# A change to a kernel

A Trainium2 kernel in Tile for eight cores. Each change is traced through the code before it is run; then its result is given, and at the end why.

## The inputs

From the reference program:

~~~python
D_MODEL = 1024
BATCH = 1
SEQ = 512
DEPTH = 1
CHUNK = 64
D_RNN = 1024
RNN_BLOCKS = 16
RNN_BLOCK_DIM = D_RNN // RNN_BLOCKS
CONV_WIDTH = 4
LRU_C = 8.0
N_HEADS = 16
N_KV_HEADS = 4
HEAD_DIM = 64
D_ATTN = N_HEADS * HEAD_DIM
D_KV = N_KV_HEADS * HEAD_DIM
IDX_HEADS = 8
IDX_DIM = 64
TOPK_MAX = 256
D_FF = 4 * D_MODEL
N_BRANCHES = 2
EPS = 1e-6
SPLITS = (D_RNN, D_RNN, D_ATTN, D_KV, D_KV, IDX_HEADS * IDX_DIM, IDX_DIM, IDX_HEADS, N_BRANCHES * D_MODEL)
D_IN = D_RNN + D_RNN + D_ATTN + D_KV + D_KV + IDX_HEADS * IDX_DIM + IDX_DIM + IDX_HEADS + N_BRANCHES * D_MODEL
kernel_name = "hybrid_rglru_dsa_block"
_drawn_inputs = setup_float32
def setup_float32(seed: int = 0) -> dict:
    key = jax.random.key(0)
    ks = jax.random.split(key, 24)
    f32 = jnp.float32
    def nrm(k, shape, scale):
        return jax.random.normal(k, shape, f32) * scale
    a0 = jax.random.uniform(ks[9], (DEPTH, D_RNN), f32, 0.9, 0.999) ** (1.0 / LRU_C)
    rg_lambda = jnp.log(a0) - jnp.log1p(-a0)
    return {
        "x": nrm(ks[0], (BATCH, SEQ, D_MODEL), 1.0),
        "norm1_w": 1.0 + nrm(ks[1], (DEPTH, D_MODEL), 0.02),
        "w_in": nrm(ks[2], (DEPTH, D_MODEL, D_IN), D_MODEL ** -0.5),
        "conv_w": nrm(ks[3], (DEPTH, CONV_WIDTH, D_RNN), CONV_WIDTH ** -0.5),
        "conv_b": nrm(ks[4], (DEPTH, D_RNN), 0.02),
        "rg_wa": nrm(ks[5], (DEPTH, RNN_BLOCKS, RNN_BLOCK_DIM, RNN_BLOCK_DIM), RNN_BLOCK_DIM ** -0.5),
        "rg_ba": nrm(ks[6], (DEPTH, D_RNN), 0.02),
        "rg_wx": nrm(ks[7], (DEPTH, RNN_BLOCKS, RNN_BLOCK_DIM, RNN_BLOCK_DIM), RNN_BLOCK_DIM ** -0.5),
        "rg_bx": nrm(ks[8], (DEPTH, D_RNN), 0.02),
        "rg_lambda": rg_lambda,
        "q_norm_w": 1.0 + nrm(ks[10], (DEPTH, HEAD_DIM), 0.02),
        "k_norm_w": 1.0 + nrm(ks[11], (DEPTH, HEAD_DIM), 0.02),
        "idx_k_norm_w": 1.0 + nrm(ks[12], (DEPTH, IDX_DIM), 0.02),
        "w_o_rnn": nrm(ks[13], (DEPTH, D_RNN, D_MODEL), D_RNN ** -0.5),
        "w_o_attn": nrm(ks[14], (DEPTH, D_ATTN, D_MODEL), D_ATTN ** -0.5),
        "gate_b": nrm(ks[15], (DEPTH, N_BRANCHES, D_MODEL), 0.02),
        "w_out": nrm(ks[16], (DEPTH, D_MODEL, D_MODEL), D_MODEL ** -0.5),
        "norm2_w": 1.0 + nrm(ks[17], (DEPTH, D_MODEL), 0.02),
        "w_ff_in": nrm(ks[18], (DEPTH, D_MODEL, D_FF), D_MODEL ** -0.5),
        "w_ff_out": nrm(ks[19], (DEPTH, D_FF, D_MODEL), D_FF ** -0.5),
    }
def setup_float32(seed=0):
    import zlib
    import numpy as np
    out = dict(_drawn_inputs(seed))
    spreads = {}
    factors = {'norm1_w': 4.131,
     'rg_ba': 8.0,
     'rg_bx': 8.0,
     'q_norm_w': 8.0,
     'k_norm_w': 8.0,
     'idx_k_norm_w': 7.249,
     'gate_b': 8.0,
     'norm2_w': 9.116}
    for name, (base, spread) in spreads.items():
        noise = np.random.default_rng([zlib.crc32(name.encode()), seed]).standard_normal(out[name].shape)
        drawn = base * np.exp(spread * noise) if base else spread * noise
        out[name] = __import__('jax').numpy.asarray(drawn.astype(out[name].dtype))
    for name, factor in factors.items():
        out[name] = (out[name] * factor).astype(out[name].dtype)
    return out
def setup_inputs():
    return {k: jnp.asarray(v).astype(jnp.bfloat16) for k, v in setup_float32(0).items()}
~~~

## The kernel

This version passes the check below.

~~~python
import ml_dtypes
import numpy as np
import concourse.bass as bass
from concourse import mybir
from concourse.kernels.custom_comms.mesh import (
    tile_mesh_allgather_device, tile_mesh_alltoall_device, tile_mesh_einops_device)
BF = mybir.dt.bfloat16
F32 = mybir.dt.float32
ACT = mybir.ActivationFunctionType
ALU = mybir.AluOpType
AX = mybir.AxisListType
CORES = ("core_a", "core_b", "hbm")
GROUPS = [list(range(8))]
EPS = 1e-6
def input_shard_spec():
    return {
        "x": (None, CORES, None),
        "conv_w": (None, None, CORES),
        "conv_b": (None, CORES),
        "rg_wa": (None, CORES, None, None),
        "rg_ba": (None, CORES),
        "rg_wx": (None, CORES, None, None),
        "rg_bx": (None, CORES),
        "rg_lambda": (None, CORES),
        "gate_b": (None, "core_a", ("core_b", "hbm")),
        "w_ff_in": (None, None, CORES),
        "w_ff_out": (None, CORES, None),
    }
def _constants():
    ident = np.eye(128, dtype=np.float32)
    misc = np.kron(np.eye(16), np.full((4, 4), 1.0 / 1024)).astype(np.float32)
    sel = np.zeros((128, 4, 64), np.float32)
    for rt in range(128):
        for f in range(4):
            sel[rt, f, (rt % 16) * 4 + f] = 1.0
    key = np.arange(512)
    vis = np.zeros((8, 512), np.float32)
    for c in range(8):
        vis[c] = np.where(key < 64 * (c + 1), -key * 1e-20, -1e30)
    return ident.astype(ml_dtypes.bfloat16), misc, vis, sel.reshape(128, 256).astype(ml_dtypes.bfloat16)
def kernel(tc, ins, outs):
    nc = tc.nc
    out = outs[0]
    identb_np, misc_np, vis_np, sel_np = _constants()
    d_identb = nc.inline_tensor(identb_np, name="c_identb")
    d_misc = nc.inline_tensor(misc_np, name="c_misc")
    d_sel = nc.inline_tensor(sel_np, name="c_sel")
    d_vis = nc.inline_tensor(vis_np, name="c_vis")
    w_in = ins["w_in"][0]
    def gather(dst, src, pattern, stream):
        tile_mesh_allgather_device(tc, dst, src, pattern, replica_groups=GROUPS, stream=stream)
    with (
        tc.sbuf_pool(name="cst", bufs=1) as cst,
        tc.sbuf_pool(name="wts", bufs=1) as wts,
        tc.sbuf_pool(name="act", bufs=1) as act,
        tc.sbuf_pool(name="wrk", bufs=2) as wrk,
        tc.psum_pool(name="ps", bufs=1) as psp,
        tc.manual_schedule(engines={mybir.EngineType.PE, mybir.EngineType.Activation, mybir.EngineType.DVE,
                                    mybir.EngineType.SP}),
    ):
        def P(shape, dt=F32, tag="a", bufs=None):
            return psp.tile(shape, dt, name="ps_" + tag, tag=tag, bufs=bufs or {"a": 5, "t": 2, "acc": 1}[tag])
        def ins_of(i):
            return i.ins if hasattr(i, "ins") else i
        def after(i, on, why):
            tc.add_manual_dep(ins_of(i), ins_of(on).name,
                              mybir.DependencyInfo(mybir.DependencyClass.Sync, mybir.DependencyReason.DATA), reason=why)
        def kp(src):
            return src.rearrange("(k p) c -> p k c", p=128)
        xo = act.tile([64, 1024], BF, name="xo", tag="xo")
        nc.sync.dma_start(out=xo[:], in_=ins["x"][0])
        vecA = cst.tile([16, 128], BF, name="vecA")
        nc.vector.memset(vecA[:], 0.0)
        nc.scalar.dma_start(out=vecA[0:8, :], in_=ins["norm1_w"][0].rearrange("(a b) -> a b", b=128))
        identb = cst.tile([128, 128], BF, name="identb")
        nc.sync.dma_start(out=identb[:], in_=d_identb[:])
        nc.scalar.dma_start(out=vecA[8:9, :].rearrange("p (a b) -> p a b", a=2),
                            in_=ins["idx_k_norm_w"][:].unsqueeze(1).to_broadcast([1, 2, 64]))
        w_ik = wts.tile([128, 8, 72], BF, name="w_ik")
        nc.sync.dma_start(out=w_ik[:], in_=kp(w_in[:, 4096:4168]))
        lamc = cst.tile([128, 1], BF, name="lamc")
        nc.scalar.dma_start(out=lamc[:], in_=ins["rg_lambda"][:].rearrange("o (p c) -> p (o c)", c=1))
        w_iq = [wts.tile([128, 8, 256], BF, name=f"w_iq{h}", tag=f"w_iq{h}") for h in range(2)]
        for hf in range(2):
            nc.sync.dma_start(out=w_iq[hf][:], in_=kp(w_in[:, 3584 + hf * 256:3840 + hf * 256]))
        w_kv = wts.tile([128, 8, 512], BF, name="w_kv", tag="s8a")
        nc.sync.dma_start(out=w_kv[:], in_=kp(w_in[:, 3072:3584]))
        vecB = cst.tile([32, 128], BF, name="vecB")
        nc.vector.memset(vecB[:], 0.0)
        q = nc.gpsimd
        q.dma_start(out=vecB[8:12, :], in_=ins["conv_w"][0])
        q.dma_start(out=vecB[12:13, :], in_=ins["conv_b"][:])
        q.dma_start(out=vecB[13:14, :], in_=ins["rg_ba"][:])
        q.dma_start(out=vecB[14:15, :], in_=ins["rg_bx"][:])
        q.dma_start(out=vecB[16:18, :], in_=ins["gate_b"][0].rearrange("o (a b) -> (o a) b", a=2))
        for r0, nm in ((18, "k_norm_w"), (19, "q_norm_w")):
            q.dma_start(out=vecB[r0:r0 + 1, :].rearrange("p (a b) -> p a b", a=2),
                        in_=ins[nm][:].unsqueeze(1).to_broadcast([1, 2, 64]))
        q.dma_start(out=vecB[0:8, :], in_=ins["norm2_w"][0].rearrange("(a b) -> a b", b=128))
        pid = nc.sync.partition_id()
        vis = cst.tile([128, 256], F32, name="vis")
        for hf in range(2):
            nc.sync.dma_start(out=vis[hf * 64:(hf + 1) * 64, :],
                              in_=d_vis[bass.ds(pid, 1), hf * 256:(hf + 1) * 256].to_broadcast([64, 256]))
        bd = []
        for nm in ("rg_wa", "rg_wx"):
            t = wts.tile([128, 128], BF, name="bd_" + nm)
            nc.vector.memset(t[:], 0.0)
            for b in range(2):
                nc.sync.dma_start(out=t[b * 64:(b + 1) * 64, b * 64:(b + 1) * 64], in_=ins[nm][0, b])
            bd.append(t)
        ones = cst.tile([128, 1], F32, name="ones")
        nc.vector.memset(ones[:], 1.0)
        nhalf = cst.tile([128, 8], F32, name="nhalf")
        nc.vector.memset(nhalf[:], -0.5)
        zer = cst.tile([1, 640], BF, name="zer")
        nc.vector.memset(zer[:], 0.0)
        blk = cst.tile([128, 2], F32, name="blk")
        nc.vector.memset(blk[:], 0.0)
        nc.vector.memset(blk[0:64, 0:1], 1.0 / 64)
        nc.vector.memset(blk[64:128, 1:2], 1.0 / 64)
        lst = act.tile([128, 129], F32, name="lst")
        nc.vector.memset(lst[:, 0:1], 3.0e38)
        identf = cst.tile([128, 128], F32, name="identf")
        nc.vector.tensor_copy(identf[:], identb[:])
        foldm = cst.tile([128, 64], F32, name="foldm")
        nc.vector.tensor_tensor(foldm[:], identf[:, 0:64], identf[:, 64:128], ALU.add)
        wps = P([128, 512], tag="acc")
        def warm(n):
            for _ in range(n):
                nc.tensor.matmul(wps[:, 0:128], lhsT=identb[:], rhs=identb[:], start=True, stop=True)
        xps = P([128, 8, 64], BF, tag="t")
        for k in range(8):
            nc.tensor.transpose(xps[:, k, :], xo[:, k * 128:(k + 1) * 128], identb[0:64, 0:64])
        vps = P([128, 16], BF, tag="t")
        nc.tensor.transpose(vps[:], vecA[:], identb[0:16, 0:16])
        warm(16)
        vt = cst.tile([128, 16], F32, name="vt")
        nc.vector.tensor_copy(vt[:], vps[:])
        nw1, iw_n = vt[:, 0:8], vt[:, 8:9]
        o32 = act.tile([128, 8, 64], F32, name="o32", tag="o32")
        oh = act.tile([128, 8, 64], BF, name="oh")
        ol = act.tile([128, 8, 64], BF, name="ol")
        nc.vector.tensor_tensor(o32[:], xps[:], nw1.unsqueeze(2).to_broadcast([128, 8, 64]), ALU.mult)
        nc.vector.tensor_copy(oh[:], o32[:])
        w_ikd = wts.tile([128, 8, 128], BF, name="w_ikd", tag="w_ikd")
        for hf in range(2):
            nc.vector.tensor_copy(w_ikd[:, :, hf * 64:(hf + 1) * 64], w_ik[:, :, 0:64])
        nc.vector.tensor_tensor(ol[:], o32[:], oh[:], ALU.subtract)
        junk = wrk.tile([128, 1024], BF, name="junk", tag="raw")
        sso = act.tile([64, 1], F32, name="sso")
        nc.scalar.activation(junk[0:64, :], xo[:], ACT.Square, accum_out=sso[:])
        st2 = act.tile([64, 2], F32, name="st2")
        nc.vector.tensor_scalar(st2[:, 0:1], sso[:], 1.0 / 1024, EPS, ALU.mult, ALU.add)
        ep2 = act.tile([128, 1], F32, name="ep2")
        nc.vector.tensor_scalar(ep2[0:64, :], st2[:, 0:1], EPS, None, ALU.mult)
        nc.vector.tensor_scalar(ep2[64:128, :], st2[:, 0:1], EPS, None, ALU.mult)
        ikps = P([128, 64])
        for n, (r, k) in enumerate([(r, k) for r in (oh, ol) for k in range(8)]):
            nc.tensor.matmul(ikps[:], lhsT=w_ikd[:, k, :], rhs=r[:, k, :], start=(n == 0), stop=(n == 15))
        warm(4)
        sqk = act.tile([64, 64], F32, name="sqk")
        nc.scalar.activation(sqk[:], ikps[0:64, :], ACT.Square)
        ikw = act.tile([128, 64], F32, name="ikw")
        nc.vector.tensor_scalar(ikw[:], ikps[:], iw_n, None, ALU.mult)
        sps = P([64, 1])
        nc.tensor.matmul(sps[:], lhsT=sqk[:], rhs=blk[0:64, 0:1], start=True, stop=True)
        nc.vector.tensor_tensor(st2[:, 1:2], sps[:], ep2[0:64, :], ALU.add)
        rs2 = act.tile([64, 2], F32, name="rs2")
        nc.gpsimd.tensor_tensor(rs2[:], st2[:], nhalf[0:64, 0:2], ALU.pow)
        sp1 = act.tile([128, 4], F32, name="sp1")
        nc.scalar.activation(sp1[:, 0:1], lamc[:], ACT.Abs)
        nc.scalar.activation(sp1[:, 1:2], sp1[:, 0:1], ACT.Exp, scale=-1.0)
        nc.scalar.activation(sp1[:, 2:3], sp1[:, 1:2], ACT.Ln, bias=1.0)
        iqps = [P([128, 2, 64], tag="t"), P([128, 2, 64])]
        def iq_cols(c):
            for n, (k, r) in enumerate([(k, r) for k in range(8) for r in (oh, ol)]):
                nc.tensor.matmul(iqps[c // 2][:, c % 2, :], lhsT=w_iq[c // 2][:, k, c % 2 * 128:c % 2 * 128 + 128],
                                 rhs=r[:, k, :], start=(n == 0), stop=(n == 15))
        iq_cols(0)
        warm(3)
        rob = [P([128, 64]), P([128, 64])]
        for c in (1, 0):
            nc.tensor.matmul(rob[c][:], lhsT=rs2[:, c:c + 1].to_broadcast([64, 128]), rhs=identf[0:64, 0:64],
                             start=True, stop=True)
        ik32 = act.tile([128, 64], F32, name="ik32")
        nc.vector.tensor_tensor(ik32[:], ikw[:], rob[1][:], ALU.mult)
        iko = act.tile([128, 2, 64], BF, name="iko")
        nc.vector.tensor_copy(iko[:, 0, :], ik32[:])
        e0last = nc.vector.tensor_tensor(iko[:, 1, :], ik32[:], iko[:, 0, :], ALU.subtract)
        ika = act.tile([128, 2, 512], BF, name="ika", tag="ika")
        gather(ika[:], iko[:], "R p a c -> S p a (R c)", "e0")
        robs = act.tile([128, 64], F32, name="robs")
        nc.scalar.copy(robs[:], rob[0][:])
        ho = act.tile([128, 8, 64], BF, name="ho")
        nc.vector.tensor_tensor(ho[:], o32[:], robs[:].unsqueeze(1).to_broadcast([128, 8, 64]), ALU.mult)
        hT = act.tile([128, 8, 512], BF, name="hT", tag="hT")
        gather(hT[:], ho[:], "R p k c -> S p k (R c)", "e0b")
        chain = []
        def wload(t, src, on=None):
            d = nc.sync.dma_start(out=t, in_=src)
            if len(chain) >= 3:
                after(d, chain[-3], "few loads in flight")
            if on is not None:
                after(d, on, "load order")
            chain.append(d)
        def wcol(name, off, n, on=None):
            t = wts.tile([128, 8, n], BF, name=name)
            wload(t[:], kp(w_in[:, bass.ds(pid * n + off, n)]), on)
            return t
        def wrows(name, src, kt, n, pieces, on=None, tag=None):
            t = wts.tile([128, kt, n], BF, name=name, tag=tag or name)
            z = kt // pieces
            for i in range(pieces):
                wload(t[:, i * z:(i + 1) * z, :], kp(src)[:, i * z:(i + 1) * z, :], on)
            return t
        w_rx = wcol("w_rx", 0, 128, e0last)
        w_q = [wrows(f"w_q{h}", w_in[:, 2048 + h * 512:2560 + h * 512], 8, 512, 2, e0last) for h in range(2)]
        w_rg = wcol("w_rg", 1024, 128)
        w_g = wcol("w_g", 4168, 256)
        w_oa = wts.tile([128, 8, 1024], BF, name="w_oa", tag="w_oa")
        wov = ins["w_o_attn"][0].rearrange("(g a y d) c -> a y d g c", g=4, a=2, y=2)
        for y in range(2):
            for a in range(2):
                wload(w_oa[a * 64:(a + 1) * 64, y::2, :], wov[a, y])
        w_or = wrows("w_or", ins["w_o_rnn"][0], 8, 1024, 4)
        w_out = wrows("w_out", ins["w_out"][0], 8, 1024, 4)
        w_f1 = wrows("w_f1", ins["w_ff_in"][0], 8, 512, 2, None, "s8a")
        for c in range(1, 4):
            iq_cols(c)
        iqh = act.tile([128, 4, 64], BF, name="iqh")
        iql = act.tile([128, 4, 64], BF, name="iql")
        for h in range(2):
            hsl = slice(2 * h, 2 * h + 2)
            nc.scalar.copy(iqh[:, hsl, :], iqps[h][:])
            nc.vector.tensor_tensor(iql[:, hsl, :], iqps[h][:], iqh[:, hsl, :], ALU.subtract)
        nc.scalar.activation(sp1[:, 1:2], sp1[:, 0:1], ACT.Exp, scale=-1.0)
        iwps = P([64, 8])
        for n, (k, r) in enumerate([(k, r) for k in range(8) for r in (oh, ol)]):
            nc.tensor.matmul(iwps[:], lhsT=r[:, k, :], rhs=w_ik[:, k, 64:72], start=(n == 0), stop=(n == 15))
        iw2 = act.tile([128, 4], F32, name="iw2")
        iwr = iwps[:].rearrange("p (h t g) -> p t h g", h=2, t=2)
        nc.vector.tensor_copy(iw2[0:64, :].rearrange("p (h g) -> p h g", h=2), iwr[:, 0])
        nc.vector.tensor_copy(iw2[64:128, :].rearrange("p (h g) -> p h g", h=2), iwr[:, 1])
        xoT = act.tile([128, 8, 64], BF, name="xoT")
        nc.scalar.copy(xoT[:], xps[:])
        accs = act.tile([128, 512], F32, name="accs", tag="accs")
        for j in range(4):
            if j % 2 == 0:
                sps2 = [P([128, 512]), P([128, 512])]
                for n, (a, b) in enumerate(((iqh, 0), (iqh, 1), (iql, 0))):
                    for hf in range(2):
                        sl = slice(hf * 64, (hf + 1) * 64)
                        nc.tensor.matmul(sps2[hf][:], lhsT=a[sl, j:j + 2, :].rearrange("p a b -> p (a b)"), rhs=ika[sl, b, :],
                                         start=(n == 0), stop=(n == 2))
            sp = sps2[j % 2]
            if j == 1:
                vps2 = P([128, 32], BF, tag="t")
                nc.tensor.transpose(vps2[:], vecB[:], identb[0:32, 0:32])
                vtB = cst.tile([128, 32], F32, name="vtB")
                nc.scalar.copy(vtB[:], vps2[:])
                cw = vtB[:, 8:12]
                dg = cst.tile([128, 4, 128], BF, name="dg")
            if j == 1:
                nc.gpsimd.tensor_scalar(sp1[:, 3:4], lamc[:], -1.0, 0.0, ALU.mult, ALU.max)
                sp4 = act.tile([128, 2], F32, name="sp4")
                nc.gpsimd.tensor_scalar(sp4[:, 0:1], sp1[:, 2:3], sp1[:, 3:4], 4.0, ALU.add, ALU.mult)
                nc.gpsimd.tensor_scalar(sp4[:, 1:2], sp4[:, 0:1], -1.0, None, ALU.mult)
            if j >= 2:
                for t in range(2):
                    jj = 2 * (j - 2) + t
                    nc.gpsimd.tensor_scalar(dg[:, jj, :], identb[:], cw[:, jj:jj + 1], None, ALU.mult)
            if j == 0:
                nc.vector.tensor_scalar(accs[:], sp[:], 0.0, iw2[:, 0:1], ALU.max, ALU.mult)
            else:
                rl = wrk.tile([128, 512], F32, name="rl", tag="raw")
                nc.scalar.activation(rl[:], sp[:], ACT.Relu)
                nc.vector.scalar_tensor_tensor(accs[:], rl[:], iw2[:, j:j + 1], accs[:], ALU.mult, ALU.add)
        kvps = P([128, 2, 64], tag="t")
        for c in range(2):
            for n, (k, r) in enumerate([(k, r) for k in range(8) for r in (oh, ol)]):
                nc.tensor.matmul(kvps[:, c, :], lhsT=w_kv[:, k, c * 128:(c + 1) * 128], rhs=r[:, k, :],
                                 start=(n == 0), stop=(n == 15))
        vvps = P([128, 2, 64], tag="t")
        for c in range(2):
            for k in range(8):
                nc.tensor.matmul(vvps[:, c, :], lhsT=w_kv[:, k, 256 + c * 128:384 + c * 128], rhs=ho[:, k, :],
                                 start=(k == 0), stop=(k == 7))
        rps = P([128, 512])
        def rx_mm(lo, hi):
            for k in range(lo, hi):
                nc.tensor.matmul(rps[:], lhsT=w_rx[:, k, :], rhs=hT[:, k, :], start=(k == 0), stop=(k == 7))
        cps = P([128, 256])
        for hf in range(2):
            nc.tensor.matmul(cps[hf * 64:(hf + 1) * 64, :], lhsT=foldm[:], rhs=accs[:, hf * 256:(hf + 1) * 256],
                             start=True, stop=True)
        rx_mm(0, 5)
        sc = act.tile([128, 256], F32, name="sc")
        nc.vector.tensor_tensor(sc[:], cps[:], vis[:], ALU.add)
        wk = act.tile([128, 256], F32, name="wk")
        def rounds(lo, hi):
            for r in range(lo, hi):
                cur = sc if r == 0 else wk
                m8 = lst[:, 1 + 8 * r:9 + 8 * r]
                nc.vector.max(m8, cur[:])
                if r < 15:
                    nc.vector.match_replace(wk[:], m8, cur[:], -3.0e38)
        rounds(0, 16)
        nw2, cb, kw = vtB[:, 0:8], vtB[:, 12:13], vtB[:, 18:19]
        hb = cst.tile([128, 5], F32, name="hb")
        nc.gpsimd.tensor_scalar(hb[:], vtB[:, 13:18], 0.5, None, ALU.mult)
        qw = cst.tile([128, 1], F32, name="qw")
        nc.gpsimd.tensor_scalar(qw[:], vtB[:, 19:20], -0.125, None, ALU.mult)
        def sums(raw, nch, dup, nm, between=None):
            sq = act.tile([128, nch, 64], F32, name="sq" + nm, tag="n0" + nm)
            nc.scalar.activation(sq[:], raw[:], ACT.Square)
            n2 = 1 if dup else 2
            s_ps = P([128, nch // 2, n2], tag="t")
            for j in range(nch // 2):
                if dup:
                    nc.tensor.matmul(s_ps[:, j, :], lhsT=sq[0:64, 2 * j:2 * j + 2, :].rearrange("p a b -> p (a b)"),
                                     rhs=blk[0:64, 0:1], start=True, stop=True)
                else:
                    nc.tensor.matmul(s_ps[:, j, :], lhsT=sq[:, 2 * j:2 * j + 2, :].rearrange("p a b -> p (a b)"),
                                     rhs=blk[:], start=True, stop=True)
            if between is not None:
                between()
            f = act.tile([128, nch // 2 * n2], F32, name="f" + nm)
            nc.scalar.activation(f[:], s_ps[:].rearrange("p a b -> p (a b)"), ACT.Identity, bias=ep2[:, 0:1])
            fr = act.tile([128, nch // 2, n2], F32, name="fr" + nm)
            nc.gpsimd.tensor_tensor(fr[:].rearrange("p a b -> p (a b)"), f[:], nhalf[:, 0:nch // 2 * n2], ALU.pow)
            return fr
        def scaled_bcast(fr, dup, wvec, nm, b_ps=None):
            b_ps = b_ps or P([128, 4, 64])
            for j in range(2):
                dst = b_ps[:, 2 * j:2 * j + 2, :].rearrange("p a b -> p (a b)")
                if dup:
                    nc.tensor.matmul(dst, lhsT=fr[:, j, 0:1].to_broadcast([128, 128]), rhs=identf[:], start=True, stop=True)
                else:
                    for gl in range(2):
                        nc.tensor.matmul(dst[gl * 64:(gl + 1) * 64, :], lhsT=fr[:, j, gl:gl + 1].to_broadcast([128, 64]),
                                         rhs=identf[:], start=True, stop=True)
            bs = act.tile([128, 4, 64], F32, name="bs" + nm, tag="n0" + nm)
            nc.scalar.activation(bs[:], b_ps[:], ACT.Copy, scale=wvec)
            return bs
        def proj(w, c=0):
            ps = P([128, 512])
            for k in range(8):
                nc.tensor.matmul(ps[:], lhsT=w[:, k, c * 128:(c + 1) * 128], rhs=hT[:, k, :], start=(k == 0), stop=(k == 7))
            return ps
        kraw = act.tile([128, 2, 2, 64], F32, name="kraw")
        for d in range(2):
            for e in range(2):
                nc.scalar.copy(kraw[d * 64:(d + 1) * 64, :, e, :], kvps[e * 64:(e + 1) * 64, :, :])
        kr4 = kraw[:].rearrange("p a b c -> p (a b) c")
        qraw = act.tile([128, 8, 64], F32, name="qraw", tag="qraw")
        vo = act.tile([128, 2, 64], BF, name="vo")
        vT = act.tile([128, 2, 512], BF, name="vT")
        nc.scalar.copy(vo[:], vvps[:])
        frk = sums(kr4, 4, True, "k")
        rx_mm(5, 8)
        rx = act.tile([128, 515], BF, name="rx")
        nc.gpsimd.memset(rx[:, 0:3], 0.0)
        nc.scalar.copy(rx[:, 3:515], rps[:])
        def q_cols(hf, ps, js):
            for j in js:
                for n, (k, r) in enumerate([(k, r) for k in range(8) for r in (oh, ol)]):
                    nc.tensor.matmul(ps[:, j, :], lhsT=w_q[hf][:, k, j * 128:(j + 1) * 128],
                                     rhs=r[:, k, :], start=(n == 0), stop=(n == 15))
        kb_ps = P([128, 4, 64])
        qps0 = P([128, 4, 64])
        q_cols(0, qps0, (0, 1))
        kvs = act.tile([128, 2, 4, 64], BF, name="kvs")
        kbs = scaled_bcast(frk, True, kw, "k", kb_ps)
        n32k = act.tile([128, 4, 64], F32, name="n32k")
        nc.gpsimd.tensor_tensor(n32k[:], kr4, kbs[:], ALU.mult)
        q_cols(0, qps0, (2, 3))
        nc.scalar.copy(kvs[:, 0], n32k[:])
        nc.gpsimd.tensor_tensor(kvs[:, 1], n32k[:], kvs[:, 0], ALU.subtract)
        kva = act.tile([128, 8, 512], BF, name="kva", tag="kva")
        gather(kva[:], kvs[:].rearrange("p a b c -> p (a b) c"), "R p a c -> S p a (R c)", "e1k")
        gather(vT[:], vo[:], "R p a c -> S p a (R c)", "e1v")
        nc.scalar.copy(qraw[:, 0:4, :], qps0[:])
        xcp = P([128, 512])
        for j in range(4):
            nc.tensor.matmul(xcp[:], lhsT=dg[:, j, :], rhs=rx[:, j:j + 512], start=(j == 0), stop=(j == 3))
        xcb = act.tile([128, 512], BF, name="xcb")
        frq0 = sums(qraw[:, 0:4, :], 4, False, "q0", lambda: nc.scalar.activation(xcb[:], xcp[:], ACT.Identity, bias=cb))
        ga = act.tile([128, 512], F32, name="ga", tag="ga")
        gt = act.tile([128, 512], F32, name="gt", tag="gt")
        g1 = act.tile([128, 512], F32, name="g1", tag="g1")
        qh = act.tile([128, 8, 64], BF, name="qh")
        ql = act.tile([128, 8, 64], BF, name="ql")
        n32q = act.tile([128, 8, 64], F32, name="n32q")
        def rg_gate(b, ps=None):
            ps = ps or P([128, 512])
            nc.tensor.matmul(ps[:], lhsT=bd[b][:], rhs=xcb[:], start=True, stop=True)
            th = act.tile([128, 512], F32, name=f"th{b}", tag=f"th{b}")
            nc.scalar.activation(th[:], ps[:], ACT.Tanh, bias=hb[:, b:b + 1], scale=0.5)
            return th
        def qsplit(hf):
            sl = slice(hf * 4, hf * 4 + 4)
            nc.scalar.copy(qh[:, sl, :], n32q[:, sl, :])
            nc.gpsimd.tensor_tensor(ql[:, sl, :], n32q[:, sl, :], qh[:, sl, :], ALU.subtract)
        def proj_k(ps, w, c, lo, hi):
            for k in range(lo, hi):
                nc.tensor.matmul(ps[:], lhsT=w[:, k, c * 128:(c + 1) * 128], rhs=hT[:, k, :], start=(k == 0), stop=(k == 7))
        th0 = rg_gate(0)
        nc.scalar.activation(ga[:], th0[:], ACT.Exp, scale=sp4[:, 1:2], bias=sp4[:, 1:2])
        qps1 = P([128, 4, 64])
        q_cols(1, qps1, (0, 1))
        qb0 = scaled_bcast(frq0, False, qw[:, 0:1], "q0")
        nc.gpsimd.tensor_tensor(n32q[:, 0:4, :], qraw[:, 0:4, :], qb0[:], ALU.mult)
        nc.scalar.activation(gt[:], th0[:], ACT.Tanh, scale=sp4[:, 0:1], bias=sp4[:, 0:1])
        q_cols(1, qps1, (2, 3))
        nc.gpsimd.tensor_tensor(g1[:], ga[:], ga[:], ALU.mult)
        nc.gpsimd.tensor_scalar(g1[:], g1[:], 1.0, 1.0, ALU.mult, ALU.add)
        nc.scalar.copy(qraw[:, 4:8, :], qps1[:])
        th1ps = P([128, 512])
        gps = P([128, 512])
        proj_k(gps, w_rg, 0, 0, 4)
        def between():
            qsplit(0)
        frq1 = sums(qraw[:, 4:8, :], 4, False, "q1", between)
        nc.gpsimd.tensor_tensor(g1[:], g1[:], gt[:], ALU.mult)
        th1 = rg_gate(1, th1ps)
        proj_k(gps, w_rg, 0, 4, 8)
        g0ps = P([128, 512])
        proj_k(g0ps, w_g, 0, 0, 4)
        nc.scalar.activation(g1[:], g1[:], ACT.Sqrt, scale=1.0 / 16)
        gate = act.tile([128, 512], F32, name="gate")
        nc.scalar.copy(gate[:], gps[:])
        x2 = act.tile([128, 512], F32, name="x2")
        nc.scalar.activation(x2[:], gps[:], ACT.Square)
        qb1 = scaled_bcast(frq1, False, qw[:, 0:1], "q1")
        n1 = nc.gpsimd.tensor_tensor(n32q[:, 4:8, :], qraw[:, 4:8, :], qb1[:], ALU.mult)
        ix = act.tile([128, 512], F32, name="ix")
        a2a = act.tile([128, 8, 3, 64], BF, name="a2a")
        def gate_evac(b, ps):
            t = wrk.tile([128, 512], F32, name="gth", tag="raw")
            nc.scalar.activation(t[:], ps[:], ACT.Tanh, bias=hb[:, 3 + b:4 + b], scale=0.5)
            nc.gpsimd.tensor_scalar(a2a[:, :, 1 + b, :], t[:].rearrange("p (s t) -> p s t", s=8), 0.5, 0.5, ALU.mult, ALU.add)
        after(nc.gpsimd.tensor_scalar(x2[:], x2[:], 0.044715, 1.0, ALU.mult, ALU.add), n1, "queries first")
        lgs = [P([128, 512]) for j in range(4)]
        def logits(g):
            while len(lgs) < 2 * g + 2:
                lgs.append(P([128, 512]))
            for n, (a, b) in enumerate(((qh, 0), (qh, 4), (ql, 0))):
                for gl in range(2):
                    sl = slice(gl * 64, (gl + 1) * 64)
                    nc.tensor.matmul(lgs[2 * g + gl][:], lhsT=a[sl, 2 * g:2 * g + 2, :].rearrange("p a b -> p (a b)"),
                                     rhs=kva[sl, b + g, :], start=(n == 0), stop=(n == 2))
        logits(0)
        proj_k(g0ps, w_g, 0, 4, 8)
        g1ps = P([128, 512])
        proj_k(g1ps, w_g, 1, 0, 4)
        vps3 = P([128, 4, 2, 128], BF, tag="t")
        for c in range(2):
            for i in range(4):
                nc.tensor.transpose(vps3[:, i, c, :], vT[:, c, i * 128:(i + 1) * 128], identb[:])
        vk = act.tile([128, 4, 4, 64], BF, name="vk")
        lb = act.tile([64, 129], F32, name="lb")
        nc.vector.tensor_copy(lb[:], lst[64:128, :])
        mn = act.tile([64, 129], F32, name="mn")
        nc.vector.tensor_tensor(mn[:], lst[0:64, :], lb[:, ::-1], ALU.min)
        thr = act.tile([128, 1], F32, name="thr")
        nc.vector.tensor_reduce(thr[0:64, :], mn[:], AX.X, ALU.max)
        nc.vector.tensor_scalar(thr[64:128, :], thr[0:64, :], -1.0e29, None, ALU.max)
        nc.vector.tensor_scalar(thr[0:64, :], thr[0:64, :], -1.0e29, None, ALU.max)
        mask = act.tile([128, 512], BF, name="mask")
        for kh in (1, 0):
            for p in range(2):
                ks = slice(kh * 64, (kh + 1) * 64)
                nc.vector.tensor_scalar(mask[p * 64:(p + 1) * 64, kh * 256:(kh + 1) * 256], sc[ks, :], thr[ks, 0:1], 1.0e30,
                                        ALU.is_lt, ALU.mult)
        pap = P([128, 8, 64], tag="acc")
        papf = pap[:].rearrange("p a b -> p (a b)")
        nc.tensor.matmul(papf, lhsT=zer[:, 0:128], rhs=zer[:, 128:640], start=True, stop=False)
        st = [dict() for _ in range(8)]
        def s_max(j):
            nm = wrk.tile([128, 1], F32, name="nm", bufs=4)
            ml = wrk.tile([128, 512], F32, name="ml", bufs=2)
            nc.vector.tensor_tensor_reduce(ml[:], lgs[j][:], mask[:], op0=ALU.add, op1=ALU.min, scale=1.0, scalar=3.0e38,
                                           accum_out=nm[:])
            st[j].update(nm=nm, ml=ml)
        def s_exp(j):
            pe = wrk.tile([128, 512], BF, name="pe", bufs=3)
            den = wrk.tile([128, 1], F32, name="den", bufs=4)
            nc.scalar.activation(pe[:], st[j]["ml"][:], ACT.Exp, bias=st[j]["nm"][:, 0:1], scale=-1.0, accum_out=den[:])
            st[j].update(pe=pe, den=den)
        def s_norm(j):
            rd = wrk.tile([128, 1], F32, name="rd", bufs=4)
            nc.vector.reciprocal(rd[:], st[j]["den"][:])
            pb = wrk.tile([128, 512], BF, name="pb", bufs=3)
            nc.vector.tensor_scalar(pb[:], st[j]["pe"][:], rd[:, 0:1], None, ALU.mult)
            st[j]["pb"] = pb
        def s_tr(j):
            tps = P([128, 4, 128], BF, tag="t")
            for t in range(4):
                nc.tensor.transpose(tps[:, t, :], st[j]["pb"][:, t * 128:(t + 1) * 128], identb[:])
            st[j]["tps"] = tps
        def s_pv(j):
            ops2 = P([128, 64])
            for gl in range(2):
                sl = slice(gl * 64, (gl + 1) * 64)
                for t in range(4):
                    nc.tensor.matmul(ops2[sl, :], lhsT=vk[:, t, j // 2, :], rhs=st[j]["pT"][:, t, sl],
                                     start=(t == 0), stop=(t == 3))
            st[j]["o"] = ops2
        def s_ot(j):
            ops2 = st[j]["o"]
            oT = wrk.tile([128, 64], BF, name="oT", bufs=3)
            nc.vector.tensor_copy(oT[:], ops2[:])
            st[j]["oT"] = oT
        def s_wo(j):
            for c in range(8):
                nc.tensor.matmul(pap[:, c, :], lhsT=w_oa[:, j, c * 128:(c + 1) * 128], rhs=st[j]["oT"][:], start=False, stop=False)
        hs = act.tile([128, 512], F32, name="hs", tag="th0")
        a2r = act.tile([128, 8, 3, 64], BF, name="a2r")
        mr = act.tile([128, 8, 64], F32, name="mr", tag="th1")
        def s_pT(j):
            pT = wrk.tile([128, 4, 128], BF, name="pT", bufs=3)
            nc.scalar.copy(pT[:], st[j]["tps"][:])
            st[j]["pT"] = pT
        s_max(0)
        nc.vector.scalar_tensor_tensor(ix[:], th1[:], 1.0, xcb[:], ALU.add, ALU.mult)
        ixm = nc.gpsimd.tensor_tensor(ix[:], ix[:], g1[:], ALU.mult)
        for i in range(12):
            if i < 8:
                s_exp(i)
            if i == 0:
                gate_evac(0, g0ps)
                qsplit(1)
                after(nc.gpsimd.tensor_tensor(x2[:], x2[:], gate[:], ALU.mult), ixm, "recurrence input first")
            if i == 1:
                nc.scalar.copy(vk[:].rearrange("p a b c -> p (a b c)"), vps3[:].rearrange("p a b c -> p (a b c)"))
            if 2 <= i < 10:
                s_pT(i - 2)
            if i == 2:
                nc.scalar.activation(x2[:], x2[:], ACT.Tanh, scale=0.7978845608028654)
                gate_evac(1, g1ps)
            if 1 <= i < 9:
                s_norm(i - 1)
            if i == 1:
                nc.vector.tensor_tensor_scan(hs[:], ga[:], ix[:], 0.0, ALU.mult, ALU.add)
            if i + 1 < 8:
                s_max(i + 1)
            if 3 <= i < 11:
                s_ot(i - 3)
            if 1 <= i < 9:
                s_tr(i - 1)
            if i in (0, 1, 4):
                logits((1, 2, 0, 0, 3)[i])
            if i == 1:
                proj_k(g1ps, w_g, 1, 4, 8)
            if 2 <= i < 10:
                s_pv(i - 2)
            if i == 3:
                nc.vector.scalar_tensor_tensor(x2[:], x2[:], 1.0, gate[:], ALU.add, ALU.mult)
                nc.gpsimd.tensor_tensor(a2a[:, :, 0, :], hs[:].rearrange("p (s t) -> p s t", s=8),
                                        x2[:].rearrange("p (s t) -> p s t", s=8), ALU.mult)
                tile_mesh_alltoall_device(tc, a2r[:].rearrange("p r a b -> p r (a b)"),
                                          a2a[:].rearrange("p r a b -> p r (a b)"), replica_groups=GROUPS, stream="e2")
            if i == 9:
                nc.vector.tensor_tensor(mr[:].rearrange("p (r i) t -> p r i t", i=2), prp[:].rearrange("p (r i) t -> p r i t", i=2),
                                        a2r[:, 0:4, 1:3, :], ALU.mult)
            if 4 <= i < 12:
                s_wo(i - 4)
            if i == 6:
                prp = P([128, 8, 64])
            if 6 <= i < 9:
                for c in range((0, 2, 5)[i - 6], (2, 5, 8)[i - 6]):
                    for k in range(8):
                        nc.tensor.matmul(prp[:, c, :], lhsT=w_or[:, k, c * 128:(c + 1) * 128], rhs=a2r[:, k, 0, :],
                                         start=(k == 0), stop=(k == 7))
        nc.tensor.matmul(papf, lhsT=zer[:, 0:128], rhs=zer[:, 128:640], start=False, stop=True)
        oph = []
        for h in range(4):
            op = P([128, 2, 64])
            nc.tensor.matmul(op[:].rearrange("p a b -> p (a b)"), lhsT=identb[:],
                             rhs=xoT[:, h * 2:(h + 1) * 2, :].rearrange("p a b -> p (a b)"), start=True, stop=False)
            oph.append(op)
        mgs = []
        for h in range(2):
            hsl = slice(h * 4, (h + 1) * 4)
            ma = act.tile([128, 4, 64], F32, name=f"ma{h}")
            nc.vector.tensor_tensor(ma[:].rearrange("p (r i) t -> p r i t", i=2), pap[:, hsl, :].rearrange("p (r i) t -> p r i t", i=2),
                                    a2r[:, 4 + 2 * h:6 + 2 * h, 1:3, :], ALU.mult)
            mg = act.tile([128, 4, 64], BF, name=f"mg{h}")
            nc.vector.tensor_tensor(mg[:], mr[:, hsl, :], ma[:], ALU.add)
            mgs.append(mg)
        x1p = act.tile([128, 2, 256], F32, name="x1p", tag="ga")
        h2a = [wts.tile([128, 4, 512], BF, name=f"h2a{h}", tag=f"w_iq{h}") for h in range(2)]
        for kh in range(2):
            for h in range(4):
                for k in range(kh * 4, kh * 4 + 4):
                    for c in range(2):
                        nc.tensor.matmul(oph[h][:, c, :], lhsT=w_out[:, k, (h * 2 + c) * 128:(h * 2 + c + 1) * 128],
                                         rhs=mgs[k // 4][:, k % 4, :], start=False, stop=False)
                if kh == 1:
                    nc.tensor.matmul(oph[h][:].rearrange("p a b -> p (a b)"), lhsT=zer[:, 0:128], rhs=zer[:, 128:256],
                                     start=False, stop=True)
                    x1w = act.tile([128, 2, 64], BF, name=f"x1w{h}")
                    x1last = nc.vector.tensor_tensor(x1w[:], oph[h][:], nw2[:, h * 2:(h + 1) * 2].unsqueeze(2).to_broadcast([128, 2, 64]),
                                                     ALU.mult)
                    gather(h2a[h // 2][:, h % 2 * 2:h % 2 * 2 + 2, :], x1w[:], "R p k c -> S p k (R c)", f"e3{h}")
        w_f2 = wrows("w_f2", ins["w_ff_out"][0], 4, 1024, 2, x1last, "w_q0")
        blk4 = cst.tile([64, 64], F32, name="blk4")
        nc.sync.dma_start(out=blk4[:], in_=d_misc[:])
        sel = cst.tile([128, 4, 64], BF, name="sel")
        nc.sync.dma_start(out=sel[:].rearrange("p a b -> p (a b)"), in_=d_sel[:])
        for h in range(4):
            nc.scalar.copy(x1p[:].rearrange("p r (t f) -> p f r t", f=4)[:, h], oph[h][:])
        x1t = act.tile([64, 4, 2, 128], F32, name="x1t", tag="g1")
        for par in range(2):
            tp = P([64, 4, 128], tag="t")
            for c in range(4):
                nc.tensor.transpose(tp[:, c, :], x1p[:, par, c * 64:(c + 1) * 64], identf[:])
            nc.scalar.copy(x1t[:, :, par, :], tp[:])
        sq4 = act.tile([64, 4], F32, name="sq4")
        for c in range(4):
            jk = wrk.tile([64, 256], F32, name="jk", bufs=1)
            nc.scalar.activation(jk[:], x1t[:, c].rearrange("p a b -> p (a b)"), ACT.Square, accum_out=sq4[:, c:c + 1])
        ff = [act.tile([128, 512], BF, name=f"ff{f}") for f in range(4)]
        fps = [P([128, 512]) for f in range(4)]
        for h in range(4):
            for f in range(4):
                for k in range(2 * h, 2 * h + 2):
                    rhs = h2a[h // 2][:, k % 4, :].rearrange("p (r c t) -> p c r t", r=8, c=4)
                    nc.tensor.matmul(fps[f][:], lhsT=w_f1[:, k, f * 128:(f + 1) * 128], rhs=rhs, start=(k == 0), stop=(k == 7))
        for f in range(4):
            for hh in range(2):
                hc = slice(hh * 256, (hh + 1) * 256)
                rl = wrk.tile([128, 256], BF, name="frl")
                nc.scalar.activation(rl[:], fps[f][:, hc], ACT.Relu)
                nc.vector.tensor_tensor(ff[f][:, hc], rl[:], rl[:], ALU.mult)
        alls = wts.tile([64, 4, 8, 256], BF, name="alls", tag="w_oa")
        outv = out[0].rearrange("(r c t) (f n) -> c t f r n", r=8, c=4, f=4)
        recvs = []
        rcvs = act.tile([128, 4, 1024], BF, name="rcvs", tag="kva")
        parts = wts.tile([128, 4, 1024], BF, name="parts", tag="w_q1")
        def finish(c):
            sp = P([64, 256], tag="t")
            for f in range(4):
                nc.tensor.matmul(sp[:], lhsT=sel[:, f, :], rhs=recvs[c][:, f * 256:(f + 1) * 256], start=(f == 0), stop=(f == 3))
            fin = act.tile([64, 256], BF, name=f"fin{c}")
            nc.vector.scalar_tensor_tensor(fin[:], sp[:], r22[:, c:c + 1], x1t[:, c].rearrange("p a b -> p (a b)"),
                                           ALU.mult, ALU.add)
            gather(alls[:, c], fin[:], "R p n -> S p R n", f"ag{c}")
            nc.sync.dma_start(out=outv[c].rearrange("t f r n -> (t f) r n"), in_=alls[:, c])
        for c in range(4):
            part = parts[:, c]
            for hf in range(2):
                ps = P([128, 512])
                for f in range(4):
                    nc.tensor.matmul(ps[:], lhsT=ff[f][:, c * 128:(c + 1) * 128], rhs=w_f2[:, f, hf * 512:(hf + 1) * 512],
                                     start=(f == 0), stop=(f == 3))
                if c == 3 and hf == 0:
                    finish(1)
                if hf == 0:
                    nc.scalar.copy(part[:, 0:512], ps[:])
                elif c < 3:
                    nc.vector.tensor_copy(part[:, 512:1024], ps[:])
                else:
                    nc.scalar.copy(part[:, 512:1024], ps[:])
            rcv = rcvs[:, c]
            tile_mesh_einops_device(tc, rcv, part, rearrange="R (S p) f -> S (R p) f", replica_groups=GROUPS, stream=f"rs{c}")
            recvs.append(rcv)
            if c == 0:
                m2p = P([64, 4], tag="acc")
                nc.tensor.matmul(m2p[:], lhsT=blk4[:], rhs=sq4[:], start=True, stop=True)
                m2 = act.tile([64, 4], F32, name="m2")
                nc.vector.tensor_scalar(m2[:], m2p[:], EPS, None, ALU.add)
                r22 = act.tile([64, 4], F32, name="r22")
                nc.vector.reciprocal(r22[:], m2[:])
            if c == 2:
                finish(0)
        for c in range(2, 4):
            finish(c)
~~~

## The check

Each version is built for the chip and then run in the instruction-level simulator with its race detector on. The run must end, and the outputs must be finite and agree with the reference within bounds. A version can fail by a data race, a semaphore race, a deadlock, NaN or inf, wrong values, a read of memory that it has not written, or a refusal by the build. The simulator fills memory that was never written with NaN and refuses most reads of bytes that still belong to an earlier tile. Tile gives a tile its slot at its first write; tiles of one tag take their slots in the order in which the code first writes them, while other ready work may be reordered; a deadlock over slots is found when the kernel is built.

## Change 1, to the kernel above

~~~diff
--- before.py
+++ after.py
@@ -224,8 +224,12 @@
             for a in range(2):
                 wload(w_oa[a * 64:(a + 1) * 64, y::2, :], wov[a, y])
         w_or = wrows("w_or", ins["w_o_rnn"][0], 8, 1024, 4)
-        w_out = wrows("w_out", ins["w_out"][0], 8, 1024, 4)
-        w_f1 = wrows("w_f1", ins["w_ff_in"][0], 8, 512, 2, None, "s8a")
+        w_out = wts.tile([128, 8, 1024], BF, name="w_out")
+        def wload_out(ks, n, on=None):
+            z = (ks.stop - ks.start) // n
+            for k in range(ks.start, ks.stop, z):
+                wload(w_out[:, k:k + z, :], kp(ins["w_out"][0])[:, k:k + z, :], on)
+        wload_out(slice(0, 2), 1)
         for c in range(1, 4):
             iq_cols(c)
         iqh = act.tile([128, 4, 64], BF, name="iqh")
@@ -534,10 +538,10 @@
                 after(nc.gpsimd.tensor_tensor(x2[:], x2[:], gate[:], ALU.mult), ixm, "recurrence input first")
             if i == 1:
                 nc.scalar.copy(vk[:].rearrange("p a b c -> p (a b c)"), vps3[:].rearrange("p a b c -> p (a b c)"))
+                nc.scalar.activation(x2[:], x2[:], ACT.Tanh, scale=0.7978845608028654)
             if 2 <= i < 10:
                 s_pT(i - 2)
             if i == 2:
-                nc.scalar.activation(x2[:], x2[:], ACT.Tanh, scale=0.7978845608028654)
                 gate_evac(1, g1ps)
             if 1 <= i < 9:
                 s_norm(i - 1)
@@ -549,27 +553,31 @@
                 s_ot(i - 3)
             if 1 <= i < 9:
                 s_tr(i - 1)
-            if i in (0, 1, 4):
-                logits((1, 2, 0, 0, 3)[i])
+            if i in (0, 1):
+                logits(i + 1)
             if i == 1:
                 proj_k(g1ps, w_g, 1, 4, 8)
             if 2 <= i < 10:
                 s_pv(i - 2)
-            if i == 3:
+            if i == 2:
                 nc.vector.scalar_tensor_tensor(x2[:], x2[:], 1.0, gate[:], ALU.add, ALU.mult)
-                nc.gpsimd.tensor_tensor(a2a[:, :, 0, :], hs[:].rearrange("p (s t) -> p s t", s=8),
+                hx = nc.gpsimd.tensor_tensor(a2a[:, :, 0, :], hs[:].rearrange("p (s t) -> p s t", s=8),
                                         x2[:].rearrange("p (s t) -> p s t", s=8), ALU.mult)
                 tile_mesh_alltoall_device(tc, a2r[:].rearrange("p r a b -> p r (a b)"),
                                           a2a[:].rearrange("p r a b -> p r (a b)"), replica_groups=GROUPS, stream="e2")
+                wload_out(slice(2, 8), 3, hx)
+                w_f1 = wrows("w_f1", ins["w_ff_in"][0], 8, 512, 2, None, "s8a")
             if i == 9:
                 nc.vector.tensor_tensor(mr[:].rearrange("p (r i) t -> p r i t", i=2), prp[:].rearrange("p (r i) t -> p r i t", i=2),
                                         a2r[:, 0:4, 1:3, :], ALU.mult)
+            if i == 3:
+                logits(3)
             if 4 <= i < 12:
                 s_wo(i - 4)
             if i == 6:
                 prp = P([128, 8, 64])
             if 6 <= i < 9:
-                for c in range((0, 2, 5)[i - 6], (2, 5, 8)[i - 6]):
+                for c in range(3 * (i - 6), min(8, 3 * (i - 5))):
                     for k in range(8):
                         nc.tensor.matmul(prp[:, c, :], lhsT=w_or[:, k, c * 128:(c + 1) * 128], rhs=a2r[:, k, 0, :],
                                          start=(k == 0), stop=(k == 7))
@@ -611,16 +619,6 @@
         nc.sync.dma_start(out=sel[:].rearrange("p a b -> p (a b)"), in_=d_sel[:])
         for h in range(4):
             nc.scalar.copy(x1p[:].rearrange("p r (t f) -> p f r t", f=4)[:, h], oph[h][:])
-        x1t = act.tile([64, 4, 2, 128], F32, name="x1t", tag="g1")
-        for par in range(2):
-            tp = P([64, 4, 128], tag="t")
-            for c in range(4):
-                nc.tensor.transpose(tp[:, c, :], x1p[:, par, c * 64:(c + 1) * 64], identf[:])
-            nc.scalar.copy(x1t[:, :, par, :], tp[:])
-        sq4 = act.tile([64, 4], F32, name="sq4")
-        for c in range(4):
-            jk = wrk.tile([64, 256], F32, name="jk", bufs=1)
-            nc.scalar.activation(jk[:], x1t[:, c].rearrange("p a b -> p (a b)"), ACT.Square, accum_out=sq4[:, c:c + 1])
         ff = [act.tile([128, 512], BF, name=f"ff{f}") for f in range(4)]
         fps = [P([128, 512]) for f in range(4)]
         for h in range(4):
@@ -629,16 +627,13 @@
                     rhs = h2a[h // 2][:, k % 4, :].rearrange("p (r c t) -> p c r t", r=8, c=4)
                     nc.tensor.matmul(fps[f][:], lhsT=w_f1[:, k, f * 128:(f + 1) * 128], rhs=rhs, start=(k == 0), stop=(k == 7))
         for f in range(4):
-            for hh in range(2):
-                hc = slice(hh * 256, (hh + 1) * 256)
-                rl = wrk.tile([128, 256], BF, name="frl")
-                nc.scalar.activation(rl[:], fps[f][:, hc], ACT.Relu)
-                nc.vector.tensor_tensor(ff[f][:, hc], rl[:], rl[:], ALU.mult)
-        alls = wts.tile([64, 4, 8, 256], BF, name="alls", tag="w_oa")
-        outv = out[0].rearrange("(r c t) (f n) -> c t f r n", r=8, c=4, f=4)
-        recvs = []
+            nc.vector.scalar_tensor_tensor(ff[f][:, 0:256], fps[f][:, 0:256], 0.0, fps[f][:, 0:256], ALU.max, ALU.mult)
+            rl = wrk.tile([128, 256], BF, name="frl")
+            nc.scalar.activation(rl[:], fps[f][:, 256:512], ACT.Relu)
+            nc.scalar.activation(ff[f][:, 256:512], rl[:], ACT.Square)
         rcvs = act.tile([128, 4, 1024], BF, name="rcvs", tag="kva")
         parts = wts.tile([128, 4, 1024], BF, name="parts", tag="w_q1")
+        x1t = act.tile([64, 4, 2, 128], F32, name="x1t", tag="g1")
         def finish(c):
             sp = P([64, 256], tag="t")
             for f in range(4):
@@ -667,6 +662,16 @@
             tile_mesh_einops_device(tc, rcv, part, rearrange="R (S p) f -> S (R p) f", replica_groups=GROUPS, stream=f"rs{c}")
             recvs.append(rcv)
             if c == 0:
+                for par in range(2):
+                    tp = P([64, 4, 128], tag="t")
+                    for cc in range(4):
+                        nc.tensor.transpose(tp[:, cc, :], x1p[:, par, cc * 64:(cc + 1) * 64], identf[:])
+                    nc.scalar.copy(x1t[:, :, par, :], tp[:])
+                sq4 = act.tile([64, 4], F32, name="sq4")
+                for cc in range(4):
+                    jk = wrk.tile([64, 256], F32, name="jk", bufs=1)
+                    nc.scalar.activation(jk[:], x1t[:, cc].rearrange("p a b -> p (a b)"), ACT.Square, accum_out=sq4[:, cc:cc + 1])
+            if c == 1:
                 m2p = P([64, 4], tag="acc")
                 nc.tensor.matmul(m2p[:], lhsT=blk4[:], rhs=sq4[:], start=True, stop=True)
                 m2 = act.tile([64, 4], F32, name="m2")
~~~

### Trace

**Step 1. The diff, hunk by hunk.**
- Hunk 1: `w_out` becomes a bare tile. `wload_out` loads k 0..1 there, and the `w_f1` load (tag `s8a`) leaves this place.
- Hunk 2: the Tanh on `x2` moves from i == 2 to i == 1.
- Hunk 3: `logits(3)` goes from i == 4 to i == 3. The all-to-all goes from i == 3 to i == 2, with the remaining `w_out` loads and `w_f1` after it. The `prp` column split changes.
- Hunk 4: the `x1t` (tag `g1`), `sq4` and `jk` code leaves its place before the feed-forward.
- Hunk 5: the relu-square is rewritten with a VectorE half and a ScalarE half. The lines that create `alls`, `outv` and `recvs` are deleted, and `x1t` is created after `parts`.
- Hunk 6: the transposes of `x1p` and the `sq4` sums go into c == 0, and `m2p`, `m2`, `r22` into c == 1.

**Step 2. Does `wload_out` cover `w_out`?** For `slice(0, 2), 1`, z = (2-0)//1 = 2, so one piece covers k = 0..1. For `slice(2, 8), 3`, z = 6//3 = 2, and the pieces start at 2, 4 and 6. The union is k = 0..7, once each. The readers are the `oph` matmuls after the loop, `lhsT=w_out[:, k, ...]`, and every k has been written by then. `after(d, on, ...)` gets `hx`, which is assigned a few lines above the call. The loads on SP wait for `hx`, a gpsimd product that needs only attention-side and recurrence work, none of which reads `w_out` or `w_f1`. No cycle arises there.

**Step 3. `w_f1` in slot `s8a`.** The earlier holder is `w_kv`, last read by the `vvps` matmuls, well before the loop. `w_f1` is bound inside `if i == 2:` in the same function, so the later use `lhsT=w_f1[:, k, ...]` finds the name. This closes.

**Step 4. Is `x2` ready for the earlier Tanh?** At i = 0 the code writes `nc.gpsimd.tensor_tensor(x2[:], x2[:], gate[:], ALU.mult)`. At i = 1 comes the Tanh, at i = 2 `nc.vector.scalar_tensor_tensor(x2[:], ...)`, then `hx`. Each depends on the one before through `x2`, and Tile draws those dependencies. `hs` comes from the scan at i = 1, and `hx` at i = 2 reads it. The exchange reads `a2a[:, :, 1 + b, :]` as well: `gate_evac(0, g0ps)` is written at i = 0 and `gate_evac(1, g1ps)` at i = 2, above the exchange in that same trip. All three planes are written first.

**Step 5. Do the five `a` slots survive the earlier `logits(3)`?**
- Before the loop the tag holds `lgs[0]`, `lgs[1]`, `g0ps` and `g1ps`, with `gps` read out by `gate` and `x2`.
- i = 0: `gate_evac(0, g0ps)` here and `s_max(0)` just before the loop release two slots, so `lgs[2]` and `lgs[3]` fit.
- i = 1: `s_max(1)` ran at i = 0 and `s_max(2)` now, so `lgs[4]` and `lgs[5]` fit beside `g1ps`.
- i = 2: `gate_evac(1, g1ps)` and `s_max(3)` release slots, and `s_pv(0)` takes one.
- i = 3: `s_ot(0)` releases that output and `s_max(4)` releases `lgs[4]`. `s_pv(1)` takes a slot, leaving it and `lgs[5]` held, so `lgs[6]` and `lgs[7]` make four.
- i = 6: `s_max(7)` precedes `prp`, and there is room.

The first read of `lgs[6]` is `s_max(6)` at i = 5, after its write. No slot cycle shows.

**Step 6. The `prp` columns.** i = 6 gives 0..2, i = 7 gives 3..5, and i = 8 gives `range(6, min(8, 9))` = 6..7. All eight columns are written before `mr` reads them at i = 9.

**Step 7. Are the operands of the new relu-square legal?** The line is `nc.vector.scalar_tensor_tensor(ff[f][:, 0:256], fps[f][:, 0:256], 0.0, fps[f][:, 0:256], ALU.max, ALU.mult)`. Both tensor inputs are `fps[f]`, a PSUM tile. The Trainium skill's page "PSUM — Partial Sum Buffer" states that a VectorE instruction may take at most one tensor input from PSUM, and that a second is read as zeros without an error. On the chip the first 256 columns of each `ff[f]` would then be max(x, 0) * 0 = 0. Whether the builder refuses this operand pair or lets it through does not show in the printed lines. Either way it is a fault: a refusal, or wrong values. The ScalarE half, Relu into `rl` and then Square, takes one input each time and is sound.

**Step 8. The moved `x1t` and `r22`.** `x1t` is written at c == 0, `sq4` right behind it, and `r22` at c == 1. `finish(0)` is first called at c == 2 and reads both `x1t[:, c]` and `r22[:, c:c + 1]` after those writes. Slot `g1` was last read as the old `g1` tile by the `ix` product. The order holds.

**Step 9. Who now defines `alls`, `outv` and `recvs`?** Hunk 5 carries `alls = wts.tile(...)`, `outv = out[0].rearrange(...)` and `recvs = []` as removed lines. Its added lines are the four relu-square lines and the `x1t` tile. Could another hunk bring the names back?
- Hunks 1 to 4 and 6 contain no assignment to any of the three.
- The headers leave no room for an unseen one. Hunk 5 goes from 16 lines to 13, moving the offset from -2 to -5, and hunk 6 starts at 667 against 662, which is -5.

In the passing kernel these three lines were the only assignments, and no module-level name matches.

The uses remain. `finish` reads `recvs[c]`, `alls[:, c]` and `outv[c]`. Before any `finish` call, the trip c = 0 emits both `ps` halves and the `rs0` exchange, then executes `recvs.append(rcv)`. Python looks up `recvs` as a global and finds nothing, so a NameError stops the tracing of the kernel.

**Step 10. Weighing.** The missing `recvs` is certain on every schedule. It strikes while the Python body is being traced, before scheduling at the exit of the context and before any simulation. The two PSUM inputs of Step 7 come slightly earlier in the trace. If the builder checks them, the refusal is of the same kind; if not, their wrong values never get computed, because the build has already stopped. The reordered loads, logits and exchange showed no fault. The forecast is that the build fails with an undefined name at `recvs.append(rcv)`, or just before it at the double PSUM operand.

Verdict before the run: the build refuses it (chance of passing: 2 in 100).

### Result

The version was refused by the build.

~~~text
AssertionError: scalar_tensor_tensor: in0 and in1 cannot both be in PSUM; an instruction reads at most one non-scalar input from PSUM (copy one to SBUF first)
~~~

## Trying a fix

Step 7 found this: in0 and in1 of the refused `scalar_tensor_tensor` are both `fps[f][:, 0:256]`, in PSUM. VectorE must hold the relu in SBUF before squaring; `ff[f]` itself can. Step 9's deleted `alls`, `outv` and `recvs` also need restoring.

~~~diff
--- before.py
+++ after.py
@@ -628,8 +628,12 @@
                     nc.tensor.matmul(fps[f][:], lhsT=w_f1[:, k, f * 128:(f + 1) * 128], rhs=rhs, start=(k == 0), stop=(k == 7))
         for f in range(4):
-            nc.vector.scalar_tensor_tensor(ff[f][:, 0:256], fps[f][:, 0:256], 0.0, fps[f][:, 0:256], ALU.max, ALU.mult)
+            nc.vector.tensor_scalar(ff[f][:, 0:256], fps[f][:, 0:256], 0.0, None, ALU.max)
+            nc.vector.tensor_tensor(ff[f][:, 0:256], ff[f][:, 0:256], ff[f][:, 0:256], ALU.mult)
             rl = wrk.tile([128, 256], BF, name="frl")
             nc.scalar.activation(rl[:], fps[f][:, 256:512], ACT.Relu)
             nc.scalar.activation(ff[f][:, 256:512], rl[:], ACT.Square)
+        alls = wts.tile([64, 4, 8, 256], BF, name="alls", tag="w_oa")
+        outv = out[0].rearrange("(r c t) (f n) -> c t f r n", r=8, c=4, f=4)
+        recvs = []
         rcvs = act.tile([128, 4, 1024], BF, name="rcvs", tag="kva")
         parts = wts.tile([128, 4, 1024], BF, name="parts", tag="w_q1")
~~~

Each VectorE instruction now reads at most one PSUM tensor, and the square runs in place over identical elements with the bf16 rounding of the passing version. No tile or space is added beyond the restored `alls` in slot `w_oa`. The three names exist before `finish` and `recvs.append(rcv)` use them. What remains is a hidden fault in the earlier exchange, loads or `logits(3)`; a recount gives at most four of five `a` slots, so passing is likely. Chance of passing: 86 in 100.

The patched version passed the check.

The run confirms that the patched version passes, though it was not run on a chip. The patch cures the fault for the check and keeps the VectorE and ScalarE halves; it gives up the single fused VectorE instruction. No run tested the restored names alone. "VectorE must hold the relu in SBUF before squaring" is too strict: a plain SBUF copy of one operand would also satisfy the message.

## Why change 1 failed

The rule that decides the case is one PSUM tensor input per VectorE instruction, from the Trainium skill's page "PSUM — Partial Sum Buffer"; reading the same bytes twice does not lift it. Before the change, ScalarE wrote the Relu into the SBUF tile `rl`, and VectorE multiplied `rl` by `rl`, so VectorE had no PSUM input there. The missing names are a second fault by the code, since Python needs an assignment before a use; no run reached it.

On a chip. The build refuses this version, so no program exists and nothing reaches a chip.

The trace in hindsight. The forecast of a refusal was right. Step 7 decided it: it quoted the line and the limit, but left open whether the builder checks it. The message settles that it does.

Step 10 put the later stop first, "an undefined name at `recvs.append(rcv)`", and kept the PSUM operand as the alternative. The assertion comes earlier in the trace, so the missing names of Step 9 were never reached.

The counts of Steps 2, 5, 6 and 9 hold on recounting: `w_out` pieces at 0, 2, 4 and 6, four slots held at i = 3, columns 0..2, 3..5 and 6..7, offsets -2 and -5.

To carry over. When a change fuses an evacuation into one VectorE instruction with two tensor inputs, check the memory of each input: at most one may lie in PSUM, even if both are the same slice. When a block is rewritten, check also that every name on its removed lines is still assigned before its uses.
